# A change to a kernel

A Trainium2 kernel in raw Bass. Each change is traced through the code before it is run; then its result is given, and at the end why.

## The inputs

From the reference program:

~~~python
D_MODEL = 1024
BATCH = 1
SEQ = 256
DEPTH = 1
SSD_INNER = 2 * D_MODEL
SSD_HEAD_DIM = 64
SSD_HEADS = SSD_INNER // SSD_HEAD_DIM
SSD_GROUPS = 8
SSD_HEADS_PER_GROUP = SSD_HEADS // SSD_GROUPS
SSD_STATE = 128
SSD_CONV = 4
SSD_CHUNK = 128
SSD_CONV_DIM = SSD_INNER + 2 * SSD_GROUPS * SSD_STATE
SC_WIDTH = D_MODEL
SC_KERNEL = 3
N_EXPERTS = 64
TOP_K = 8
N_EXPERT_GROUPS = 8
TOPK_EXPERT_GROUPS = 4
D_EXPERT = 256
ROUTED_SCALE = 2.5
MOE_BLOCK = 128
LN_EPS = 1e-5
RMS_EPS = 1e-5
ALPHA = (2.0 * DEPTH) ** 0.25
BETA = (8.0 * DEPTH) ** -0.25
_IN_SIZES = (SSD_INNER, SSD_CONV_DIM, SSD_HEADS, SC_WIDTH, SC_WIDTH, SC_WIDTH, D_MODEL, D_MODEL)
IN_COLS = int(sum(_IN_SIZES))
IN_SPLITS = [int(v) for v in np.cumsum(_IN_SIZES)[:-1]]
DEPTH_2 = 2
HEAD_DIM = 64
FOX_HEADS = 8
FOX_WIDTH = FOX_HEADS * HEAD_DIM
POOL_GROUPS = 4
POOL_WINDOWS = (2, 4, 8, 16)
POOL_WIDTH = D_MODEL - FOX_WIDTH
POOL_GROUP_DIM = POOL_WIDTH // POOL_GROUPS
Q_BLOCK = 128
DECAY_LORA = 64
def setup_inputs(seed=0):
    out = dict(first_inputs(seed))
    for name, value in second_inputs(seed + 1).items():
        if name != "x":
            out[name + "_2"] = value
    return out
def setup_inputs(seed=0):
    import zlib
    import numpy as np
    out = dict(_drawn_inputs(seed))
    spreads = {}
    factors = {'ssd_conv_b': 8.0,
     'ssd_D': 7.569,
     'ssd_norm_w': 2.861,
     'hy_q_gain_2': 4.024,
     'hy_k_gain_2': 4.089,
     'rw_k_k_2': 6.462,
     'rw_ln_b_2': 6.932}
    for name, (base, spread) in spreads.items():
        noise = np.random.default_rng([zlib.crc32(name.encode()), seed]).standard_normal(out[name].shape)
        drawn = base * np.exp(spread * noise) if base else spread * noise
        out[name] = __import__('jax').numpy.asarray(drawn.astype(out[name].dtype))
    for name, factor in factors.items():
        out[name] = (out[name] * factor).astype(out[name].dtype)
    return out
~~~

## The kernel

This version passes the check below. Parts that the changes do not touch are left out, as marked.

~~~python
from contextlib import ExitStack
import numpy as np
import concourse.bass as bass
from concourse import mybir
from concourse.alu_op_type import AluOpType as ALU
ACT = mybir.ActivationFunctionType
F32 = mybir.dt.float32
F32R = mybir.dt.float32r
BF16 = mybir.dt.bfloat16
I32 = mybir.dt.int32
AX = mybir.AxisListType.X
P = 128
T = 256
D = 1024
ALPHA = 2.0 ** 0.25
TILE = 128
SLOT = 16 * TILE
RING = 7
NARROW = 4
RING_KB = 10
HI_KB = RING_KB + 8 * RING
HIS = 3
AREA = HI_KB + 8 * HIS
N_EXPERTS = 64
FIXED = 5
# ... lines 26 to 31 left out
        self.flag, self.limit, self.after, self.items, self.adds = flag, limit, after, [], 0
# ... lines 33 to 37 left out
        self.flags = None
    def into(self):
        return self.open[-1].items if self.open else self.items
    def do(self, after, emit):
        count = self.side if self.open else self.main
        for b in self.open:
            b.adds += 1
        count.count += 1
        self.into().append((tuple(flat(after)), emit, count, 1))
        return (count, count.count)
# ... lines 48 to 51 left out
    def load_flags(self, after, row):
        self.flags = (tuple(flat(after)), row)
        self.items.append(("flags",))
    def branch(self, flag, limit, after=()):
# ... lines 56 to 86 left out
    def act(self, after, out, in_, func=ACT.Copy, **kw):
        return self.do(after, lambda e: e.activation(out, in_, func, **kw))
    def tt(self, after, out, a, b, op):
        return self.do(after, lambda e: e.tensor_tensor(out, a, b, op=op))
    def ts(self, after, out, a, s1, op0, s2=None, op1=ALU.bypass, **kw):
        return self.do(after, lambda e: e.tensor_scalar(out, a, s1, s2, op0=op0, op1=op1, **kw))
    def stt(self, after, out, a, s, b, op0, op1):
        return self.do(after, lambda e: e.scalar_tensor_tensor(out, a, s, b, op0=op0, op1=op1))
    def copy(self, after, out, a):
        return self.do(after, lambda e: e.tensor_copy(out, a))
    def recip(self, after, out, a):
        return self.do(after, lambda e: e.reciprocal(out, a))
    def fill(self, after, out, value):
        return self.do(after, lambda e: e.memset(out, value))
    def mm(self, after, *calls):
        def emit(e):
            for out, lhsT, rhs, start, stop in calls:
                ins = e.matmul(out, lhsT, rhs, start=start, stop=stop, skip_group_check=True)
            return ins
        return self.do(after, emit)
    def tr(self, after, ident, *calls):
        def emit(e):
            for out, in_ in calls:
                n = in_.shape[0]
                ins = e.transpose(out, in_, ident[0:n, 0:n])
            return ins
        return self.do(after, emit)
# ... lines 114 to 121 left out
        self.t, self.free = t, []
# ... lines 123 to 126 left out
        self.index, self.key, self.tiles, self.split = index, key, tiles, split
        self.done = []
class Core:
    def __init__(self, nc, ctx, ins):
# ... lines 131 to 139 left out
        self.banks = [Bank(ctx.enter_context(nc.psum_tensor(f"ps{i}", [P, 512], F32))) for i in range(8)]
# ... lines 141 to 145 left out
    def buf(self, name, kb, shape, dt=F32):
        n = 1
        for s in shape[1:]:
            n *= s
        assert kb * 1024 + n * (2 if dt == BF16 else 4) <= 212800, (name, kb)
        return self.nc.alloc_sbuf_tensor_at(name, list(shape), dt, offset=self.base + int(kb * 1024))
    def load(self, out, in_, after=(), queue=None):
# ... lines 153 to 184 left out
class Stream:
    def __init__(self, core, plan, wts, experts):
        self.core, self.experts = core, experts
        self.order, self.order_ready, self.regs = None, [], None
# ... lines 189 to 194 left out
        self.lo = [core.buf(f"wlo{i}", kb, [P, SLOT], F32R) for i, kb in enumerate(at[:RING])]
        self.hi = [core.buf(f"whi{i}", HI_KB + 8 * i, [P, SLOT], F32R) for i in range(HIS)]
        self.before = [()] * len(at)
# ... lines 198 to 231 left out
    def find(self, key):
        return next(s for s in self.slots if s.key == key)
# ... lines 234 to 242 left out
    def issue_expert(self, s, free):
        _, place, part, group = s.key
# ... lines 245 to 257 left out
        else:
            waits = lambda: [free(), self.order_ready]
            self.core.sp.append((waits, sorted_))
    def split(self, s, engine=None):
        core, last = self.core, s.hi_prev
        engine = engine or self.lo_engines[s.index % len(self.lo_engines)]
        s.lo = self.lo[s.place]
        a = core.act.act([s.landed, last.done if last else []], s.hi[:, 0:s.n], s.raw[:, 0:s.n])
        b = engine.tt([a], s.lo[:, 0:s.n], s.raw[:, 0:s.n], s.hi[:, 0:s.n].bitcast(F32), ALU.subtract)
        s.ready = [a, b]
    def take(self, key):
        s = self.slots[self.next]
        assert s.key == key, (s.key, key)
        self.next += 1
        self.issue(s.index + len(self.raw))
        self.look(s, self.lead - self.late)
        return s
    def look(self, s, n):
        upto, left = s.index, n - (not s.split)
# ... lines 277 to 280 left out
    def ahead(self, upto, engine=None, now=None):
        while self.nready < min(upto, len(self.slots)):
            f = self.slots[self.nready]
            if f.split and now and not now.split and now.key[0] == "expert":
                break
            self.nready += 1
            if f.split:
                self.split(f, engine)
            else:
                f.ready = [f.landed]
# ... lines 291 to 295 left out
KINDS = dict(f=iter(FIXED_PAIRS), s=iter(SOLOS), p=iter(PAIRS), q=iter(QUADS))
GROUPS = [next(KINDS[k]) for k in "ffqsqsqsqpqsqssqsqsppppppppp"]
# ... lines 298 to 304 left out
C_CONVW = param("ssd_conv_w", 128)
# ... lines 306 to 309 left out
C_LN1G = param("ln1_g", 8)
C_LN1B = param("ln1_b", 8)
# ... lines 312 to 317 left out
C_EPS = param("eps", 4)
# ... lines 319 to 327 left out
C_KA = param("rw_k_a", 8)
C_RK = param("rw_r_k", 8)
NPAR = sum(k for _, k in PARAMS)
def plan():
    out = []
    def add(key, tiles, split=True):
        out.append((key, tiles, split))
    def pair(key, mat, m0, nk=8, split=True):
        add(key, [(mat, P * k, m0 + P * m) for k in range(nk) for m in range(2)], split)
    def rows(key, *r0):
# ... lines 338 to 351 left out
    for what, mat, m0 in (("sc_b", "w_in", 6176), ("sc_out", "w_sc_out", 0), ("gb", "w_in", 10272)):
        for i in range(4):
            pair((what, i), mat, m0 + 256 * i)
            j = {"sc_b": -4, "sc_out": 0, "gb": 4}[what] + i
            if j > 1:
                rows(("ada", 6 + j), *spare[j - 2])
    pair(("ga", 0), "w_in", 9248)
    rows(("ada", 14), *spare[6])
    for i in range(8):
        pair(("z", i), "w_in", 256 * i)
        if i < 5:
            rows(("ada", 15 + i), *spare[7 + i])
    for i in range(1, 4):
        pair(("ga", i), "w_in", 9248 + 256 * i)
    for i in range(8):
        add(("ssd_out", i), [("w_ssd_out", P * k, P * m) for k in range(8 * (i % 2), 8 * (i % 2) + 8) for m in (i - i % 2, i - i % 2 + 1)])
        if i % 2:
            rows(("ada", 20 + i // 2), *spare[12 + i // 2])
    for i in range(4):
        pair(("w_o", i), "w_o", 256 * i)
# ... lines 372 to 382 stand in the diff
        for half in range(2):
            add((key, half), [(mat, P * k, m0 + P * m) for k in range(4 * half, 4 * half + 4) for m in range(4)], split)
    def ffn(n):
        for m in range(22):
            add(("gate_up", n, m), [(f"{w}{n}", P * k, P * m) for k in range(8) for w in ("ffn_gate", "ffn_up")])
        tiles = [(f"ffn_down{n}", P * k, P * m) for m in range(8) for k in range(22)]
        for i in range(11):
            add(("down", n, i), tiles[16 * i:16 * i + 16])
# ... lines 391 to 400 left out
    for i, k0 in enumerate((4, 6, 0, 2)):
# ... lines 402 to 417 left out
def constants():
# ... lines 419 to 422 left out
    tri = (k[:, None] <= k[None, :]) * 1.0
# ... lines 424 to 429 left out
    bump = np.maximum(FIXED - e, 0) * 1000.0
    c["bump"] = np.broadcast_to(bump, (P, N_EXPERTS))
    c["own"] = np.stack([np.tile(bump, 2), np.tile(e, 2)], axis=1)
# ... lines 433 to 454 left out
def layer(S, keys, x, evac, banks, nk=8, steps=2, half=None):
    K = S.core
    hi, lo, ready = x
    mts = {}
    mine = {}
    for key in keys:
        tiles = list(enumerate(S.find(key).tiles))
        n = len(tiles) // 2
        mine[key] = tiles if half is None else tiles[n * half:n * (half + 1)]
        for _, (mat, _, m0) in mine[key]:
            mts.setdefault((mat, m0), len(mts))
    for key in keys:
        s = S.find(key) if half else S.take(key)
        nt = len(mine[key])
        for n, (t, (mat, k0, m0)) in enumerate(mine[key]):
            mt, k = mts[mat, m0], k0 // P
            pairno, odd = divmod(mt, 2)
            first, last = k == 0 and odd == 0, k == nk - 1
            if first:
                bank = banks[K.turn % len(banks)]
                K.turn += 1
            after = [s.ready if n == 0 else [], bank.free if first else [], ready[k]]
            o = bank[:, T * odd:T * (odd + 1)]
            w = slice(TILE * t, TILE * (t + 1))
            if s.split:
                tok = K.pe.mm(after, (o, s.hi[:, w], hi[:, k, :], first, False), (o, s.hi[:, w], lo[:, k, :], False, False),
                              (o, s.lo[:, w], hi[:, k, :], False, last))
            else:
                tok = K.pe.mm(after, (o, s.raw[:, w], hi[:, k, :], first, last))
            if n == nt - 1:
                s.done.append(tok)
            if last and (odd == 1 or mt == len(mts) - 1):
                bank.free = evac(pairno, bank, tok)
            if S.late and n == nt // 4:
                S.look(s, S.lead)
            if (n + 1) % max(1, nt // steps) == 0:
                yield
def weave(main, side, per, jobs=()):
    jobs = iter(jobs)
    for _ in main:
        for _ in range(per):
# ... lines 496 to 501 left out
    for _ in gen:
        for _ in range(n - 1):
# ... lines 504 to 508 left out
def drain(*gens):
    for gen in gens:
        for _ in gen:
            pass
def halves(ap):
    return ap.rearrange("p (i t) -> p i t", i=2)
def split_x(K, xh, xl, k, x32, after, eng=None):
    a = K.act.act(after, xh[:, k, :], x32)
    b = (eng or K.dve).tt([a], xl[:, k, :], x32, xh[:, k, :].bitcast(F32), ALU.subtract)
    return [a, b]
class InverseRoot:
    def __init__(self, K, bank, eps):
        self.K, self.bank, self.eps = K, bank, eps
        self.cols = K.buf(f"root{K.nroot}", 8 + K.nroot / 32, [P, 2])[:, :]
        K.nroot += 1
        self.early = K.act.act([K.t_par], self.cols[:, 0:1], K.par[:, C_EPS:C_EPS + 1], ACT.Sqrt)
    def add(self, ready, tile, first, last):
        b = self.bank
        self.done = self.K.pe.mm([ready, b.free if first else []], *[
            (b[:, i:i + 1], tile[:, P * i:P * (i + 1)], self.K.c["mean"][:, 0:1], first and i == 0, last) for i in range(2)])
# ... lines 529 to 533 left out
        K, b = self.K, self.bank
        t = K.act.act([self.done, self.early], self.cols, b[:, 0:2], ACT.Sqrt, bias=K.par[:, C_EPS + self.eps:C_EPS + self.eps + 1])
        b.free = [t]
        return K.dve.recip([t], self.cols, self.cols)
    def row(self, t):
        K, b = self.K, self.bank
        t = K.pe.mm([t, b.free], *[(b[:, P * i:P * (i + 1)], self.cols[:, i:i + 1].to_broadcast([P, P]), K.c["ident"][:, :], i == 0, True) for i in range(2)])
        return b[:, 0:T], t
def layer_norm(K, src, ready, sq, bm, bv, sq_free, out, dst=None, mean=None, gain=None):
    dst = dst or src
    made = []
    if mean:
        for j in range(8):
            made.append(K.dve.stt([ready[j], mean[2]], dst[:, j, :], src[:, j, :], mean[0], mean[1], ALU.subtract, ALU.subtract))
    else:
        for j in range(8):
            if gain:
                tg = K.pe.mm([ready[j], K.t_cst, gain[2].free if j == 0 else []], (gain[2][:, 0:T], K.par[:, gain[0] + j:gain[0] + j + 1].to_broadcast([P, P]),
                                                              src[:, j, :], j == 0, j == 7))
            t = K.pe.mm([ready[j], bm.free if j == 0 else [], K.t_cst],
                        (bm[:, 0:T], K.c["mean"][:, :], src[:, j, :], j == 0, j == 7))
        for j in range(8):
            made.append(K.dve.tt([t], dst[:, j, :], src[:, j, :], bm[:, 0:T], ALU.subtract))
        bm.free = [made]
    if gain:
        _, gmean, bg, tile, spare = gain
        a = K.dve.ts([t, gmean[1]], spare, bm[:, 0:T], gmean[0], ALU.mult)
        a = K.dve.stt([a, tg], tile, bg[:, 0:T], 1.0 / D, spare, ALU.mult, ALU.subtract)
        bm.free, bg.free = [made, a], [a]
    root = InverseRoot(K, bv, 0)
    root.squares(dst, made, sq, sq_free)
    r, t = root.row(root.columns())
    late = []
    for j in range(8):
        late.append((j, K.dve.tt([t], dst[:, j, :], dst[:, j, :], r, ALU.mult)))
        if j == 3 and gain:
            tg = K.dve.tt([a, t], tile, tile, r, ALU.mult)
        if j > 1:
            out(*late[j - 2])
    bv.free = [late[7][1]]
    out(*late[6])
    out(*late[7])
    return tg if gain else t
def modulation(K, S, i, share=False):
    s = S.take(("ada", i))
    sums, late = [], []
# ... lines 580 to 594 left out
        K.prod_free = [t]
# ... lines 596 to 599 left out
        K.mod_ready[j] = K.dve.stt([t, K.t_par], K.mod[:, j:j + 1], K.acc[:, j:j + 1], plus, K.par[:, C_BADA + j:C_BADA + j + 1], ALU.add, ALU.add)
def first_block(K, S):
    pe, act, dve, pool = K.pe, K.act, K.dve, K.pool
    B = K.banks
    A = AREA
# ... lines 605 to 611 left out
    K.csil = csil = K.buf("csil", A + 64, [P, D])
# ... lines 613 to 623 left out
    K.scr = K.buf("scr", A + 115, [P, D], BF16)
# ... lines 625 to 628 left out
    K.prod = K.buf("prod", A + 96, [P, D])
    K.prod_free, K.prod_also = [], []
    t_x = K.load(xf[:, :, :], K.ins["xT"].rearrange("p (j t) -> p j t", t=T))
    setup(K)
    par, t_par, ident = K.par, K.t_par, K.c["ident"]
    K.t_csil = K.load(csil[:, :], K.ins["c"].to_broadcast([P, D]))
    S.issue(1)
    t_mask = K.load(mask[:, :], K.cst("mask"), queue=act)
    K.t_csil = act.act([K.t_csil], csil[:, :], csil[:, :], ACT.Silu)
# ... lines 638 to 640 left out
    made = [dve.tt([t], xf[:, j, :], xf[:, j, :], B[0][:, 0:T], ALU.subtract) for j in range(8)]
    mods = [modulation(K, S, j, True) for j in range(8)]
    S.lead = 1
# ... lines 644 to 651 left out
    drain(mods[0])
    t_r = B[7].free = [dve.copy([t], rs[:, :], r)]
    h_ready = []
    for j in range(8):
# ... lines 656 to 661 left out
        if j < 7:
            drain(mods[j + 1])
# ... lines 664 to 666 left out
        tiles = [(B[m // 2][:, T * (m % 2):T * (m % 2 + 1)], slice(TILE * m, TILE * (m + 1))) for m in range(16)]
# ... lines 668 to 671 left out
        done = [pe.mm([s.ready], (o, s.lo[:, w], h_hi[:, j, :], False, j == 7)) for o, w in tiles]
# ... lines 673 to 675 left out
        B[i].free = [act.act([done[2 * i + 1], K.prod_free], ch[:, 2 * i:2 * i + 2, :], halves(B[i][:, :]))]
# ... lines 677 to 679 left out
        b.free = [dve.tt([done[9 + 2 * i], B[i].free], o, halves(b[:, :]), o, ALU.mult)]
# ... lines 681 to 706 left out
        t1 = dve.ts([t, ta], dA[:, :], d, K.small[0:32, 0:1], ALU.mult, -1.0, ALU.mult)
        t2 = dve.fill([t], z2, 0.0)
        t3 = dve.do([t1, t2], lambda e: e.tensor_tensor_scan(Acs[:, :], dA[:, :], z2, 0.0, ALU.add, ALU.add))
# ... lines 710 to 712 left out
        tt = pe.tr([t3, K.t_cst, b.free], ident,
                   *[(b[:, 32 * i:32 * (i + 1)], d[:, P * i:P * (i + 1)]) for i in range(2)],
                   *[(b[:, 64 + 32 * i:96 + 32 * i], Acs[:, P * i:P * (i + 1)]) for i in range(2)])
        t4 = dve.copy([tt], dtT[:, :, :], b[:, 0:64].rearrange("p (i h) -> p i h", i=2))
        t5 = dve.copy([tt], AcsT[:, :, :], b[:, 64:128].rearrange("p (i h) -> p i h", i=2))
        b.free = [t4, t5]
# ... lines 719 to 721 left out
    drain(layer(S, ["dt"], h, evac_dt, dense, steps=1))
    late = []
    def silu_late():
        for made, o, t in late:
# ... lines 726 to 747 left out
    drain(side)
    drain(layer(S, [("xs", i) for i in range(8)], h, conv(xs, 0, xs_made), dense))
# ... lines 750 to 842 left out
    def jobs(n, later=0, share=True):
# ... lines 844 to 846 left out
        for _ in range(later):
            yield lambda: None
        yield lambda: next(m)
        yield lambda: (next(m), drain(last))
# ... lines 851 to 891 left out
    drain(side)
# ... lines 893 to 896 left out
    K.prod, K.prod_also = K.buf("prod2", A + 44, [P, D]), y_made
# ... lines 898 to 920 left out
    def roots(n):
        o, b = r8[:, 4 * n:4 * n + 4, :], ms[n]
        t = act.act([st["ms"], y_made], o, b[:, 0:8].rearrange("p (g i) -> p g i", i=2), ACT.Sqrt, scale=4.0, bias=par[:, C_EPS:C_EPS + 1])
        b.free = [t]
# ... lines 925 to 927 left out
    def norm_y(groups):
        def lo(f, i, a):
# ... lines 930 to 950 left out
    for g in range(8):
        if g < 5:
            more = jobs(15 + g)
        else:
            more = [lambda: roots(0), lambda: (next(st["mod"]), drain(st["mod"]))] if g == 5 else []
# ... lines 956 to 960 left out
    drain(side)
# ... lines 962 to 964 left out
    drain(side)
# ... lines 966 to 981 left out
    sq1 = K.buf("sq1", A + 32, [P, 8, T])
    x1 = K.buf("x1", A + 40, [P, 8, T])
    setup_late(K)
    t_xa = K.load(xa[:, :, :], K.ins["xT"].rearrange("p (j t) -> p j t", t=T), after=[y_ready], queue=act)
    for i in range(4):
        weave(layer(S, [("ssd_out", 2 * i), ("ssd_out", 2 * i + 1)], (y_hi, y_lo, y_ready), evac_ssd(i), dense, nk=16), (), 0, jobs(20 + i, 1, False))
    drain(st["mod"])
    t_xa = act.act([t_xa], xa[:, :, :], xa[:, :, :], ACT.Copy, scale=ALPHA)
    v_ready = []
    def evac_o(pairno, bank, done):
        for i in range(2):
            j = 2 * pairno + i
# ... lines 994 to 1015 stand in the diff
    iota = K.c["iota"]
# ... lines 1017 to 1036 stand in the diff
        w = s.raw[:, P * (k // 2) + 64 * (k % 2):P * (k // 2) + 64 * (k % 2) + 64]
        t = pe.mm([s.ready, h2_ready[k], b.free if k == 0 else []],
                  *[(b[:, 64 * i:64 * (i + 1)], h2[:, k, P * i:P * (i + 1)], w, k == 0 and i == 0, k == 7) for i in range(2)])
    s.done.append(t)
    sig = K.buf("sig", R, [P, 2, 64])
    bi = K.buf("bi", R + 0.5, [P, 2, 64])
    bm = K.buf("bm", R + 1, [P, 2, 64])
    mr = K.buf("mr", R + 1.5, [P, 2, 64])
# ... lines 1045 to 1050 left out
    gsum = K.buf("gsum", R + 3.6875, [P, 2])
    M = K.buf("M", R + 4, [P, 2, 64], BF16)
    tri = K.buf("tri", R + 4.25, [P, P], BF16)
    ones = K.buf("ones", R + 4.5, [P, P], BF16)
    one_of = K.buf("one_of", R + 4.75, [64, 64], BF16)
    G = K.buf("G", R + 5, [P, 2, 64])
    Gs = K.buf("Gs", R + 5.5, [P, 2, 2, 64], F32R)
    rm = K.buf("rm", R + 6.5, [P, 2, 64])
    rmT = K.buf("rmT", R + 7, [64, T], BF16)
    flags = K.buf("flags", R + 7.5, [1, len(GROUPS)], I32)
    gc = K.buf("gc", R + 7.625, [P, 2])
    junk = K.buf("junk", R + 7.6875, [P, 8])
    order = K.buf("order", R + 7.75, [1, N_EXPERTS], I32)
    rmU = K.buf("rmU", R + 1.5, [P, 2, 64])
    kb = K.buf("kb", R + 2, [64, 64])
    tie = K.buf("tie", R + 2.25, [64, 64])
    Pi = K.buf("Pi", R + 2.5, [64, 64])
    Pib = K.buf("Pib", R + 2.75, [64, 64], BF16)
    rmTu = K.buf("rmTu", R + 3, [64, T], BF16)
    kc = K.buf("kc", R + 3.75, [64, 2])
    cb = K.buf("cb", R + 3.875, [64, 2], BF16)
    GT = K.buf("GT", R, [64, T])
    t_sig = act.act([t], sig[:, :, :], halves(b[:, 0:P]), ACT.Sigmoid)
    b.free = [t_sig]
    t = dve.copy([K.t_late], tri[:, :], K.c["tri"])
    t_bf = [t, dve.fill([], ones[:, :], 1.0), dve.copy([K.t_cst], one_of[:, :], ident[0:64, 0:64])]
    bias = K.c["router_bias"]
# ... lines 1078 to 1081 left out
    one = gs[:, :].unsqueeze(2).to_broadcast([P, 16, 8])
    for i in range(2):
        a = slice(8 * i, 8 * i + 8)
        other = gs[:, a].unsqueeze(1).to_broadcast([P, 8, 8])
        one = gs[:, a].unsqueeze(2).to_broadcast([P, 8, 8])
        t1 = dve.tt([t], eq[:, a, :], other, one, ALU.is_equal)
        t2 = dve.tt([t], gt[:, a, :], other, one, ALU.is_gt)
        t1 = dve.tt([t1], eq[:, a, :], eq[:, a, :], K.c["before"].rearrange("p (g h) -> p g h", g=8), ALU.mult)
        t3 = dve.tt([t1, t2], gt[:, a, :], gt[:, a, :], eq[:, a, :], ALU.add)
        t3 = dve.do([t3], lambda e, a=a: e.tensor_reduce(cnt[:, a], gt[:, a, :], AX, ALU.add))
        t3 = dve.ts([t3], cnt[:, a], cnt[:, a], 4.0, ALU.is_ge, -1e30, ALU.mult)
        c = cnt[:, a].unsqueeze(2).to_broadcast([P, 8, 8])
        t3 = dve.tt([t3], bm[:, i, :].rearrange("p (g h) -> p g h", g=8), bi[:, i, :].rearrange("p (g h) -> p g h", g=8), c, ALU.add)
        t3 = dve.do([t3], lambda e, i=i: e.max(out=mx[:, i, :], in_=bm[:, i, :]))
        t3 = dve.do([t3], lambda e, i=i: e.match_replace(out=mr[:, i, :], in_to_replace=mx[:, i, :], in_values=bm[:, i, :], imm_value=-2e30))
# ... lines 1097 to 1102 stand in the diff
        return [st["g"]]
    def evac_up(_, bank, done):
        t = dve.tt([done, st["g"]], hs[:, :, :], halves(bank[:, :]), hs[:, :, :], ALU.mult)
# ... lines 1106 to 1184 stand in the diff
    sg = K.buf("sg", A + 112, [P, T])
    hm = K.buf("hm", A + 113, [P, T])
    hmT = K.buf("hmT", A + 114, [P, 2, P])
# ... lines 1188 to 1200 stand in the diff
        for half in range(2):
            b = B[5 + half]
            t = pe.mm([made["P"], n_made, b.free, free[f"xg{q}"]],
                      *[(b[:, P * f:P * (f + 1)], n[:, i, 512 * half + P * f:512 * half + P * (f + 1)], Pm[:, q, i, :],
                         f == 0 and i == 0 and n is n_hi, False) for f in range(4) for i in range(2) for n in (n_hi, n_lo)])
            o, src = xg[:, q, 4 * half:4 * half + 4, :], b[:, :].rearrange("p (f s) -> p f s", f=4)
            out.append(act.act([t], o, src) if half == 0 else dve.copy([t], o, src))
            b.free = [out[-1]]
        made[f"xg{q}"] = out
    def places(g, j, q, z):
# ... lines 1211 to 1213 left out
        t = pe.mm([b.free, t_rm, made["P"], t_G, t_bf],
                  *[(b[w * e:w * (e + 1), 0:T], one_of[:, g[e]:g[e] + 1].to_broadcast([64, w]), rmT[:, :], True, True) for e in range(n)],
                  *[(b[:, T:T + 2 * n], Pm[:, q, i, :], Gs[:, i, :, g[0]:g[0] + n], False, i == 1) for i in range(2)])
# ... lines 1217 to 1222 left out
        b.free = [a, c]
        made[f"PT{z}"], made[f"gc{q}"] = a, c
    def up(b, q, ws):
        n = len(ws) // 2
        w = P // n
        for half in range(2):
            calls = []
            for k in range(4 * half, 4 * half + 4):
                for e in range(n):
                    calls.append((b[w * e:w * (e + 1), :], xg[:, q, k, w * e:w * (e + 1)],
                                  ws[n * half + e].raw[:, 512 * (k % 4):512 * (k % 4 + 1)], k == 0, k == 7))
            mine = ws[n * half:n * (half + 1)]
            t = pe.mm([b.free if half == 0 else [], made[f"xg{q}"], [s.ready for s in mine]], *calls)
            for s in mine:
                s.done.append(t)
        free[f"xg{q}"] = [t]
        made["up"] = t
# ... lines 1240 to 1242 left out
        b.free = free["sg"] = free[f"gc{q}"] = [t]
# ... lines 1244 to 1248 left out
        b.free = [t]
        made["hmT"] = t
    def down(q, ws):
        out, w = [], P // len(ws)
        for n in range(2):
            b, o = B[5 + n], slice(512 * n, 512 * (n + 1))
            t = pe.mm([b.free, made["hmT"], [s.ready for s in ws]],
                      *[(b[w * e:w * (e + 1), :], hmT[:, k, w * e:w * (e + 1)], s.raw[:, D * k + 512 * n:D * k + 512 * (n + 1)],
                         k == 0, k == 1) for k in range(2) for e, s in enumerate(ws)])
            a = act.act([t, free[f"y{q}"]], y_hi[:, q, o], b[:, :])
            a = dve.tt([a], y_lo[:, q, o], b[:, :], y_hi[:, q, o].bitcast(F32), ALU.subtract)
# ... lines 1260 to 1263 left out
        free["hmT"] = [t]
        made[f"y{q}"] = out
    def combine(q, z):
        calls = []
        for m in range(8):
            o = acc[m // 2][:, T * (m % 2):T * (m % 2 + 1)]
            for y in (y_hi, y_lo):
                calls.append((o, y[:, q, P * m:P * (m + 1)], PT[z], False, False))
# ... lines 1272 to 1285 stand in the diff
        if i:
            combine(r, r)
        turn(B[7])
        if then:
            gather(r)
            places(then, 0, r, r)
        wd = [S.take(("expert", p, 2, g)) for p in g]
        down(q, wd)
        flag = FLAGS.index(g)
        before = dict(free), [list(flat(b.free)) for b in B]
        for j in range(1, ROUNDS[len(g)]):
# ... lines 1297 to 1300 left out
            places(g, j, q, 2)
# ... lines 1302 to 1317 left out
    v_ready, x2_ready = [], []
# ... lines 1319 to 1322 left out
    def out_x2(j, t):
        x2_ready.append(act.act([t], x2[:, j, :], v3[:, j, :], ACT.Identity, bias=par[:, C_LN2B + j:C_LN2B + j + 1],
                                scale=par[:, C_LN2G + j:C_LN2G + j + 1]))
        if j % 2:
            norm.pair(j // 2, x2, x2_ready[j - 1:], after)
    after = [made["acc"]] + [s.done for s in S.user[RING:]]
# ... lines 1329 to 1331 left out
def layer_across(S, keys, x, evac, banks):
    K = S.core
    hi, lo, ready = x
    mine = [banks[(K.turn + i) % len(banks)] for i in range(2)]
    K.turn += 2
    for n, key in enumerate(keys):
        s = S.take(key)
        for q in range(4):
            k = 4 * n + q
            w = slice(512 * q, 512 * (q + 1))
            first, last = k == 0, k == 4 * len(keys) - 1
# ... lines 1343 to 1356 left out
    def __init__(self, K, total, sq, r=None, gain=None, hi=None, lo=None):
        self.K, self.total, self.sq, self.r, self.gain, self.hi, self.lo = K, total, sq, r, gain, hi, lo
        self.ready = [None] * 8
        self.done = []
    def pair(self, n, x, ready, after=(), eng=None):
        K = self.K
# ... lines 1363 to 1374 left out
        self.done = [t] if eng is K.pool else [self.done, t]
    def sums(self):
        o = self.total[:, 0, :]
        self.done = [self.K.pool.tt(self.done, o, o, self.total[:, 1, :], ALU.add)]
# ... lines 1379 to 1385 left out
        (row, t), cols = self.finish(bank, [self.total[:, 0, :]])
# ... lines 1387 to 1406 left out
def fox(K, S, x2, x2_ready, after, norm, out):
# ... lines 1408 to 1488 left out
    drain(layer(S, [("q", 0)], h, later(evac_qk(0)), dense), layer(S, ["hy_f"], h, later(evac_f), dense, steps=1))
# ... lines 1490 to 1589 left out
    drain(norm_qk)
# ... lines 1591 to 1647 left out
    drain(side)
    drain(project(2), project(3))
# ... lines 1650 to 1656 left out
def ffn(K, S, n, x, x_ready, norm, out, after=()):
# ... lines 1658 to 1696 left out
    for m in range(22):
        drain(layer(S, [("gate_up", n, m)], h, later(m), dense))
# ... lines 1699 to 1712 left out
    drain(layer(S, [("down", n, i) for i in range(11)], (m_hi, m_lo, m_ready), evac_down, dense, nk=22))
# ... lines 1714 to 1717 left out
def rwkv(K, S, x, x_ready, norm, out):
# ... lines 1719 to 1787 left out
    drain(mix("a"), mix("k"))
# ... lines 1789 to 1806 left out
    drain(layer(S, ["wa1"], product("w"), evac_lora(0, ACT.Tanh), dense, steps=1, half=0))
    drain(layer(S, ["wa1"], product("a"), evac_lora(1, ACT.Copy), dense, steps=1, half=1))
    t_low1 = last()
    drain(layer(S, ["wa2"], (lora, None, [low_made[0]]), evac_sig(lambda j: quads(sig[:, j, :]), C_W0, sig_made), dense, nk=1, steps=1, half=0))
    drain(layer(S, ["wa2"], (lora[:, 1:2, :], None, [low_made[1]]), evac_sig(lambda j: both(bk, j, 1, 1), C_A0, a_made), dense, nk=1, steps=1, half=1))
# ... lines 1812 to 1817 left out
    drain(mix("r"))
# ... lines 1819 to 1825 left out
    drain(halve("r", t_low1), mix("v"))
# ... lines 1827 to 1879 left out
    drain(layer(S, [("rw_k", 0)], product("k"), evac_k(0), dense))
# ... lines 1881 to 2161 left out
    drain(bonus_steps)
# ... lines 2163 to 2175 left out
    drain(levels, centered, more)
# ... lines 2177 to 2180 left out
    def fill(c, place):
        for gen, n in filler.get((c, place), ()):
            for _ in range(n):
                next(gen, None)
# ... lines 2185 to 2268 left out
    for half in range(2):
        drain(back[0][half], back[1][half])
# ... lines 2271 to 2278 left out
    drain(layer(S, [("rw_o", i) for i in range(4)], (o_hi, o_lo, o_ready), evac_out, B[0:4]))
# ... lines 2280 to 2423 left out
~~~

## The check

Each version is built for the chip and then run in the instruction-level simulator with its race detector on. The run must end, and the outputs must be finite and agree with the reference within bounds. A version can fail by a data race, a semaphore race, a deadlock, NaN or inf, wrong values, a read of memory that it has not written, or a refusal by the build. The simulator fills memory that was never written with NaN and refuses most reads of bytes that still belong to an earlier tile.

## Change 1, to the kernel above

~~~diff
--- before.py
+++ after.py
@@ -372,11 +372,12 @@
     add("router", [("w_router", P * k, 0) for k in range(4)], False)
     pair("sh_gate", "sh_gate", 0)
     pair("sh_up", "sh_up", 0)
-    add("sh_down", [("sh_down", P * k, P * m) for m in range(8) for k in range(2)])
     for group in GROUPS:
         for half in range(2):
             for p in group:
                 add(("expert", p, half, group), range(16), False)
+        if group == GROUPS[0]:
+            add("sh_down", [("sh_down", P * k, P * m) for m in range(8) for k in range(2)])
         for p in group:
             add(("expert", p, 2, group), range(16), False)
     def across(key, mat, m0, split=True):
@@ -994,22 +995,43 @@
             v_ready.append(dve.stt([done, t_xa, K.mod_ready[16 + j]], v[:, j, :], bank[:, T * i:T * (i + 1)],
                                    K.mod[:, 16 + j:17 + j], xa[:, j, :], ALU.mult, ALU.add))
         return v_ready[-2:]
-    gmean = K.buf("gmean", A + 61, [P, 2, T])
-    t = pe.mm([B[6].free], (B[6][:, 0:16], K.c["mean"][:, :], par[:, C_LN1G:C_LN1G + 16], True, True))
-    t_gb = dve.do([t], lambda e: e.tensor_reduce(K.small[:, 16:18], B[6][:, 0:16].rearrange("p (n j) -> p n j", n=2), AX, ALU.add))
-    B[6].free = [t_gb]
+    g, bias, scale = par[:, C_LN1G:C_LN1G + 8], par[:, C_LN1B:C_LN1B + 8], K.mod[:, 32:40]
+    weights = K.buf("ln_weights", A + 61, [P, 8, 2, 2])
+    b0 = K.buf("ln_b0", A + 61.125, [P, 8])
+    both = K.buf("ln_both", A + 61.25, [P, 8])
+    sums = K.buf("ln_sums", A + 61.375, [P, 2, 8])
+    three = K.buf("ln_three", A + 61.5, [P, 8, 3])
+    rows = K.buf("ln_rows", A + 62, [3, D])
+    b6 = B[6]
+    t = pe.mm([b6.free], (b6[:, 0:8], K.c["mean"][:, :], bias, True, True))
+    t = dve.do([t], lambda e: e.tensor_reduce(K.small[:, 17:18], b6[:, 0:8], AX, ALU.add))
+    b6.free = [t]
+    t = dve.ts([t], b0[:, :], bias, K.small[:, 17:18], ALU.subtract)
+    t = [t, dve.fill([K.ada_last], weights[:, :, 0, 0], 1.0 / D), dve.stt([t], weights[:, :, 0, 1], g, 1.0 / D, g, ALU.mult, ALU.mult),
+         dve.ts([t], weights[:, :, 1, 0], g, 1.0 / D, ALU.mult), dve.stt([t], weights[:, :, 1, 1], g, 1.0 / D, b0[:, :], ALU.mult, ALU.mult),
+         dve.tt([t, K.mod_ready[32:40]], three[:, :, 0], b0[:, :], scale, ALU.mult), dve.ts([], three[:, :, 1], scale, -1.0, ALU.mult),
+         dve.copy([K.mod_ready[24:32]], three[:, :, 2], K.mod[:, 24:32]), dve.tt([], both[:, :], g, scale, ALU.mult),
+         dve.tt([t], sums[:, 0, :], b0[:, :], b0[:, :], ALU.mult)]
+    t_ln = t
+    t = pe.mm([t, b6.free], (b6[:, 0:8], K.c["mean"][:, :], sums[:, 0, :], True, True))
+    t = dve.do([t], lambda e: e.tensor_reduce(K.small[:, 18:19], b6[:, 0:8], AX, ALU.add))
+    t_b2 = dve.ts([t], K.small[:, 18:19], K.small[:, 18:19], 1e-5, ALU.add)
+    b6.free = [t_b2]
+    for n in range(2):
+        bank = B[6 + n]
+        t = pe.tr([t_ln, bank.free], ident, *[(bank[0:3, P * j:P * (j + 1)], three[:, 4 * n + j, :]) for j in range(4)])
+        bank.free = [dve.copy([t], rows[:, 512 * n:512 * (n + 1)], bank[0:3, :])]
+    ln = dict(weights=weights, both=both, sums=sums, rows=rows, ready=[t_ln, t_b2, B[6].free, B[7].free])
+    bm = B[4]
     for i in range(4):
         drain(layer(S, [("w_o", i)], (m_hi, m_lo, m_ready), lambda _, b, d, i=i: evac_o(i, b, d), dense))
+        for j in range(max(0, 2 * i - 2), 2 * i if i < 3 else 8):
+            t = pe.mm([v_ready[j], bm.free if j == 0 else []], (bm[:, 0:T], K.c["mean"][:, :], v[:, j, :], j == 0, j == 7))
     for i in range(RING, RING + 4):
         S.before[i] = m_ready
     S.late = 0
-    x1_ready = []
-    def out_x1(j, t):
-        x1_ready.append(act.act([t], x1[:, j, :], v[:, j, :], ACT.Identity, bias=par[:, C_LN1B + j:C_LN1B + j + 1],
-                                scale=par[:, C_LN1G + j:C_LN1G + j + 1]))
-    t = layer_norm(K, v, v_ready, sq1, B[3], B[4], [], out_x1, gain=(C_LN1G, (K.small[:, 16:17], t_gb), B[5], gmean[:, 0, :], gmean[:, 1, :]))
-    return x1, x1_ready, (K.small[:, 17:18], gmean[:, 0, :], [t, t_gb])
-def moe(K, S, x1, x1_ready, x1_mean, norm):
+    return v, t, ln
+def moe(K, S, v, t_mean, ln, norm):
     pe, act, dve = K.pe, K.act, K.dve
     B, A, R = K.banks, AREA, AREA + 56
     par, ident = K.par, K.c["ident"]
@@ -1017,20 +1039,62 @@
     h2 = K.buf("h2", A, [P, 8, T])
     h2_hi = K.buf("h2_hi", A + 8, [P, 8, T], F32R)
     h2_lo = K.buf("h2_lo", A + 48, [P, 8, T], F32R)
-    v2 = K.buf("v2", A + 24, [P, 8, T])
     sq2 = K.buf("sq2", A + 32, [P, 8, T])
+    x1 = K.buf("x1", A + 40, [P, 8, T])
     n_hi = K.buf("n_hi", A + 16, [P, 2, D], F32R)
     n_lo = K.buf("n_lo", A + 32, [P, 2, D], F32R)
-    hs = K.buf("hs", A + 100, [P, 2, T])
-    hs_hi = K.buf("hs_hi", A + 102, [P, 2, T], F32R)
-    hs_lo = K.buf("hs_lo", A + 104, [P, 2, T], F32R)
+    hs = K.buf("hs", A + 112, [P, 2, T])
+    hs_hi = K.buf("hs_hi", A + 65, [P, 2, T], F32R)
+    hs_lo = K.buf("hs_lo", A + 115, [P, 2, T], F32R)
+    weights, sums = ln["weights"], ln["sums"]
+    cols = K.buf("ln_cols", AREA + 61.6875, [P, 2, 3])
+    roots = K.buf("ln_roots", AREA + 61.75, [P, 2, 4])
+    rows = K.buf("ln_rows2", A + 66, [3, T])
+    bm, bs = B[4], B[5]
+    for j in range(8):
+        t_d = dve.tt([t_mean], v[:, j, :], v[:, j, :], bm[:, 0:T], ALU.subtract)
+        t = act.act([t_d], sq2[:, j, :], v[:, j, :], ACT.Square)
+        calls = [(bs[:, 4 * i + 2 * n:4 * i + 2 * n + 2], x[:, j, P * i:P * (i + 1)], weights[:, j, n, :], j + n + i == 0, j == 7)
+                 for n, x in enumerate((sq2, v)) for i in range(2)]
+        t = pe.mm([t, ln["ready"], bs.free if j == 0 else []], *calls)
+    bm.free = [t_d]
+    s3 = sums[:, :, 0:4]
+    t = dve.copy([t, ln["ready"]], s3, bs[:, 0:8].rearrange("p (i n) -> p i n", i=2))
+    bs.free = [t]
+    var, gg, m, gb = (sums[:, :, n] for n in range(4))
+    r, r1, rr, w = (roots[:, :, n] for n in range(4))
+    t_r = act.act([t], r, var, ACT.Sqrt, bias=par[:, C_EPS:C_EPS + 1])
+    a = dve.tt([t], w, m, m, ALU.mult)
+    a = dve.tt([a], gg, gg, w, ALU.subtract)
+    t_r = dve.recip([t_r], r, r)
+    a = dve.tt([a, t_r], gg, gg, r, ALU.mult)
+    a = dve.stt([a], gg, gb, 2.0, gg, ALU.mult, ALU.add)
+    a = dve.tt([a], gg, gg, r, ALU.mult)
+    a = act.act([a], r1, gg, ACT.Sqrt, bias=K.small[:, 18:19])
+    early = act.act([t_r], K.small[:, 20:21], K.small[:, 18:19], ACT.Sigmoid)
+    balpha = K.buf("ln_balpha", AREA + 61.875, [P, 8])
+    t_alpha = dve.ts([], balpha[:, :], par[:, C_LN1B:C_LN1B + 8], ALPHA, ALU.mult)
+    t_one = dve.fill([], cols[:, :, 2], 1.0)
+    a = dve.recip([a], cols[:, :, 0], r1)
+    t_rr = dve.tt([a], rr, r, cols[:, :, 0], ALU.mult)
+    a = dve.tt([t_rr], cols[:, :, 1], rr, m, ALU.mult)
+    br, bt = B[6], B[7]
+    t_rr = pe.mm([t_rr, br.free], *[(br[:, P * i:P * (i + 1)], roots[:, i, 2:3].to_broadcast([P, P]), ident[:, :], i == 0, True) for i in range(2)])
+    t = pe.tr([a, t_one, bt.free], ident, *[(bt[0:3, P * i:P * (i + 1)], cols[:, i, :]) for i in range(2)])
+    t_rows = act.act([t], rows[:, :], bt[0:3, 0:T])
+    bt.free = [t_rows]
     h2_ready, h2_split = [], []
-    def out_h2(j, t):
-        t = act.act([t, K.mod_ready[32 + j], K.mod_ready[24 + j]], h2[:, j, :], v2[:, j, :], ACT.Identity,
-                    scale=K.mod[:, 32 + j:33 + j], bias=K.mod[:, 24 + j:25 + j])
+    for j in range(8):
+        b, o = B[j // 2], slice(T * (j % 2), T * (j % 2 + 1))
+        t = pe.mm([t_rows, b.free if j % 2 == 0 else []], (b[:, o], ln["rows"][:, P * j:P * (j + 1)], rows[:, :], j % 2 == 0, True))
+        a = dve.stt([t_rr], h2[:, j, :], v[:, j, :], ln["both"][:, j:j + 1], br[:, 0:T], ALU.mult, ALU.mult)
+        t = dve.tt([a, t], h2[:, j, :], h2[:, j, :], b[:, o], ALU.add)
         h2_ready.append(t)
-        h2_split.append(split_x(K, h2_hi, h2_lo, j, h2[:, j, :], [t]))
-    layer_norm(K, x1, x1_ready, sq2, B[3], B[4], [], out_h2, dst=v2, mean=x1_mean)
+        if j % 2:
+            b.free = [t]
+    br.free = [a]
+    for j in range(8):
+        h2_split.append(split_x(K, h2_hi, h2_lo, j, h2[:, j, :], [h2_ready[j]]))
     s = S.take("router")
     b = B[7]
     for k in range(8):
@@ -1097,6 +1161,7 @@
         t_M = dve.tt([t3], M[:, i, :], mr[:, i, :], bm[:, i, :], ALU.is_lt)
     two = [B[5], B[6]]
     hs_ready = []
+    S.ahead(S.find("sh_down").index + 1)
     st = {}
     def evac_gate(_, bank, done):
         st["g"] = act.act([done], hs[:, :, :], halves(bank[:, :]), ACT.Silu)
@@ -1106,79 +1171,19 @@
         for i in range(2):
             hs_ready.append(split_x(K, hs_hi, hs_lo, i, hs[:, i, :], [t]))
         return [t]
-    drain(layer(S, ["sh_gate"], (h2_hi, h2_lo, h2_split), evac_gate, two))
-    drain(layer(S, ["sh_up"], (h2_hi, h2_lo, h2_split), evac_up, two))
-    S.before[RING + 4] = S.before[RING + 5] = [hs_ready]
-    b = B[7]
-    t = pe.mm([b.free, t_bf, t_M], (b[:, 0:64], tri[:, :], M[:, 0, :], True, True),
-              (b[:, 64:P], ones[:, :], M[:, 0, :], False, False), (b[:, 64:P], tri[:, :], M[:, 1, :], False, True),
-              *[(b[0:64, P:P + 64], ones[:, 0:64], M[:, i, :], False, i == 1) for i in range(2)],
-              *[(b[0:64, P + 64:P + 65], M[:, i, :], ones[:, 0:1], False, i == 1) for i in range(2)])
-    own = K.c["own"]
-    t1 = dve.tt([t], kb[:, :], b[0:64, P:P + 64], K.c["bump"][0:64, :], ALU.add)
-    t2 = dve.tt([t], kc[:, 0:1], b[0:64, P + 64:P + 65], own[0:64, 0:1], ALU.add)
-    t3 = dve.copy([t], cb[:, 0:1], b[0:64, P + 64:P + 65])
-    t4 = dve.copy([K.t_late], cb[:, 1:2], own[0:64, 1:2])
-    t_rm = dve.tt([t], rmU[:, :, :], halves(b[:, 0:P]), M[:, :, :], ALU.mult)
-    b.free = [t1, t2, t3, t_rm]
-    t1 = dve.stt([t1, t2], tie[:, :], kb[:, :], kc[:, 0:1], K.c["upto"][0:64, :], ALU.is_equal, ALU.mult)
-    t1 = dve.stt([t1], kb[:, :], kb[:, :], kc[:, 0:1], tie[:, :], ALU.is_gt, ALU.add)
-    t1 = dve.do([t1], lambda e: e.tensor_reduce(kc[:, 1:2], kb[:, :], AX, ALU.add))
-    t_Pi = dve.ts([t1, K.t_late], Pi[:, :], iota[0:64, 0:64], kc[:, 1:2], ALU.is_equal)
-    t_Pib = dve.copy([t_Pi], Pib[:, :], Pi[:, :])
     n_made = []
     for i in range(2):
         for q in range(2):
-            b = two[q]
+            b = B[2 * i + q]
             t = pe.tr([b.free, h2_ready], ident, *[(b[:, P * f:P * (f + 1)], h2[:, 4 * q + f, P * i:P * (i + 1)]) for f in range(4)])
             o = slice(512 * q, 512 * (q + 1))
             t1 = act.act([t], n_hi[:, i, o], b[:, :])
             t2 = dve.tt([t1], n_lo[:, i, o], b[:, :], n_hi[:, i, o].bitcast(F32), ALU.subtract)
             b.free = [t2]
             n_made.append(t2)
-    b = B[4]
-    t = pe.mm([b.free, t_Pib, t3, t4], (b[0:1, 0:64], cb[:, 1:2], Pib[:, :], True, True), (b[0:1, 64:P], cb[:, 0:1], Pib[:, :], False, True))
-    t1 = dve.copy([t], order[:, :], b[0:1, 0:64])
-    S.order, S.order_ready = order, [t1]
-    t2 = dve.copy([t], K.small[0:1, 0:64], b[0:1, 64:P])
-    b.free = [t1, t2]
-    t1 = [dve.do([t2], lambda e, f=f, n=n, o=o: e.tensor_reduce(flags[:, o], K.small[0:1, f].rearrange("p (g e) -> p g e", e=n), AX, ALU.max))
-          for f, n, o in ((slice(0, 4), 2, slice(0, 2)), (slice(4, 12), 1, slice(2, 10)), (slice(12, 32), 2, slice(10, 20)),
-                          (slice(32, 64), 4, slice(20, 28)))]
-    for q in (pe, act, dve):
-        q.load_flags(t1, flags[:, :])
-    b = B[7]
-    t = pe.tr([b.free, t_rm], ident, *[(b[0:64, P * i:P * (i + 1)], rmU[:, i, :]) for i in range(2)])
-    t_rm = dve.copy([t], rmTu[:, :], b[0:64, 0:T])
-    b.free = [t_rm]
-    t = pe.mm([b.free, t_Pib], *[(b[:, 64 * i:64 * (i + 1)], rmTu[:, P * i:P * (i + 1)], Pib[:, :], i == 0, True) for i in range(2)],
-              (b[0:64, P:P + T], Pib[:, :], rmTu[:, :], False, True))
-    t1 = dve.copy([t], rm[:, :, :], halves(b[:, 0:P]))
-    t2 = dve.copy([t], rmT[:, :], b[0:64, P:P + T])
-    b.free = t_rm = [t1, t2]
-    t = dve.tt([t_M], G[:, :, :], sig[:, :, :], M[:, :, :], ALU.mult)
-    t = dve.do([t], lambda e: e.tensor_reduce(gsum[:, :], G[:, :, :], AX, ALU.add))
-    t = dve.recip([t], gsum[:, :], gsum[:, :])
-    t = [dve.ts([t], G[:, i, :], G[:, i, :], gsum[:, i:i + 1], ALU.mult, 2.5, ALU.mult) for i in range(2)]
-    b = B[4]
-    t = pe.tr([b.free, t], ident, *[(b[0:64, P * i:P * (i + 1)], G[:, i, :]) for i in range(2)])
-    t = dve.copy([t], GT[:, :], b[0:64, 0:T])
-    b.free = [t]
-    t = pe.mm([t, t_Pi], *[(b[:, 64 * i:64 * (i + 1)], GT[:, P * i:P * (i + 1)], Pi[:, :], i == 0, True) for i in range(2)])
-    t = dve.copy([t], Gs[:, :, 0, :], halves(b[:, 0:P]))
-    t_G = dve.tt([t], Gs[:, :, 1, :], halves(b[:, 0:P]), Gs[:, :, 0, :].bitcast(F32), ALU.subtract)
-    b.free = [t_G]
-    s = S.take("sh_down")
-    for n, (_, k0, m0) in enumerate(s.tiles):
-        m, k = m0 // P, k0 // P
-        o = B[m // 2][:, T * (m % 2):T * (m % 2 + 1)]
-        wh, wl = s.hi[:, P * n:P * (n + 1)], s.lo[:, P * n:P * (n + 1)]
-        first = k == 0 and m % 2 == 0
-        t_acc = pe.mm([s.ready, hs_ready[k], B[m // 2].free if first else []],
-                      (o, wh, hs_hi[:, k, :], first, False), (o, wh, hs_lo[:, k, :], False, False),
-                      (o, wl, hs_hi[:, k, :], False, False))
-    s.done.append(t_acc)
-    t_x1 = act.act([h2_ready], x1[:, :, :], x1[:, :, :], ACT.Copy, scale=ALPHA)
+    drain(layer(S, ["sh_gate"], (h2_hi, h2_lo, h2_split), evac_gate, two))
+    drain(layer(S, ["sh_up"], (h2_hi, h2_lo, h2_split), evac_up, two))
+    S.before[RING + 4] = S.before[RING + 5] = [hs_ready]
     Pm = K.buf("Pm", A + 108, [P, 2, 2, P], F32R)
     PT = [K.buf("PT", A + 110, [P, 2, T], F32R)[:, q, :] for q in range(2)] + [K.buf("PT2", A + 64, [P, T], F32R)[:, :]]
     xg = K.buf("xg", A + 100, [P, 2, 8, P])
@@ -1188,13 +1193,13 @@
     y_hi = K.buf("ye_hi", A + 24, [P, 2, D], F32R)
     y_lo = K.buf("ye_lo", A, [P, 2, D], F32R)
     acc = B[0:4]
-    free = {"xg0": [t_acc], "xg1": [t_acc], "y0": [n_made], "y1": [n_made]}
+    free = {"xg0": [], "xg1": [], "sg": [hs_ready], "hm": [hs_ready]}
     made = {}
     def onehot(g, j, q):
         n = len(g)
         w = P // n
-        made["P"] = dve.tt([t_rm, K.t_late, free.get(f"P{q}")], Pm[:, q, :, :].rearrange("p i (e s) -> p i e s", e=n),
-                           rm[:, :, g[0]:g[0] + n].unsqueeze(3).to_broadcast([P, 2, n, w]),
+        made["P"] = dve.tt([made["rm"], K.t_late, free.get(f"P{q}")], Pm[:, q, :, :].rearrange("p i (e s) -> p i e s", e=n),
+                           made["places"][:, :, g[0]:g[0] + n].unsqueeze(3).to_broadcast([P, 2, n, w]),
                            iota[:, w * j:w * (j + 1)].unsqueeze(1).unsqueeze(1).to_broadcast([P, 2, n, w]), ALU.is_equal)
     def gather(q):
         out = []
@@ -1272,14 +1277,85 @@
         t = pe.mm([made[f"y{q}"], made[f"PT{z}"]], *calls)
         free[f"y{q}"] = free[f"PT{z}"] = [t]
         made["acc"] = t
+    b = B[7]
+    t = pe.mm([b.free, t_bf, t_M], (b[:, 0:64], tri[:, :], M[:, 0, :], True, True),
+              (b[:, 64:P], ones[:, :], M[:, 0, :], False, False), (b[:, 64:P], tri[:, :], M[:, 1, :], False, True),
+              *[(b[0:64, P:P + 64], ones[:, 0:64], M[:, i, :], False, i == 1) for i in range(2)],
+              *[(b[0:64, P + 64:P + 65], M[:, i, :], ones[:, 0:1], False, i == 1) for i in range(2)])
+    own = K.c["own"]
+    t_rm = dve.tt([t], rmU[:, :, :], halves(b[:, 0:P]), M[:, :, :], ALU.mult)
+    made["rm"], made["places"] = t_rm, rmU
     onehot(GROUPS[0], 0, 0)
+    t1 = dve.tt([t], kb[:, :], b[0:64, P:P + 64], K.c["bump"][0:64, :], ALU.add)
+    t2 = dve.tt([t], kc[:, 0:1], b[0:64, P + 64:P + 65], own[0:64, 0:1], ALU.add)
+    t3 = dve.copy([t], cb[:, 0:1], b[0:64, P + 64:P + 65])
+    t4 = dve.copy([K.t_late], cb[:, 1:2], own[0:64, 1:2])
+    b.free = [t1, t2, t3, t_rm]
+    t1 = dve.stt([t1, t2], tie[:, :], kb[:, :], kc[:, 0:1], K.c["upto"][0:64, :], ALU.is_equal, ALU.mult)
+    t1 = dve.stt([t1], kb[:, :], kb[:, :], kc[:, 0:1], tie[:, :], ALU.is_gt, ALU.add)
+    t1 = dve.do([t1], lambda e: e.tensor_reduce(kc[:, 1:2], kb[:, :], AX, ALU.add))
+    t_Pi = dve.ts([t1, K.t_late], Pi[:, :], iota[0:64, 0:64], kc[:, 1:2], ALU.is_equal)
+    t_Pib = dve.copy([t_Pi], Pib[:, :], Pi[:, :])
     gather(0)
+    t = pe.mm([b.free, t_Pib, t3, t4], (b[0:1, 0:64], cb[:, 1:2], Pib[:, :], True, True), (b[0:1, 64:P], cb[:, 0:1], Pib[:, :], False, True))
+    t1 = dve.copy([t], order[:, :], b[0:1, 0:64])
+    S.order, S.order_ready = order, [t1]
+    t2 = dve.copy([t], K.small[0:1, 0:64], b[0:1, 64:P])
+    b.free = [t1, t2]
+    t1 = [dve.do([t2], lambda e, f=f, n=n, o=o: e.tensor_reduce(flags[:, o], K.small[0:1, f].rearrange("p (g e) -> p g e", e=n), AX, ALU.max))
+          for f, n, o in ((slice(0, 4), 2, slice(0, 2)), (slice(4, 12), 1, slice(2, 10)), (slice(12, 32), 2, slice(10, 20)),
+                          (slice(32, 64), 4, slice(20, 28)))]
+    for q in (pe, act, dve):
+        q.load_flags(t1, flags[:, :])
+    bq = B[0]
+    t = pe.mm([bq.free], *[(bq[:, P * i:P * (i + 1)], roots[:, i, 0:1].to_broadcast([P, P]), ident[:, :], i == 0, True) for i in range(2)])
+    t_x1 = []
+    for j in range(8):
+        a = dve.stt([t], x1[:, j, :], v[:, j, :], par[:, C_LN1G + j:C_LN1G + j + 1], bq[:, 0:T], ALU.mult, ALU.mult)
+        t_x1.append(act.act([a, t_alpha], x1[:, j, :], x1[:, j, :], ACT.Identity, bias=balpha[:, j:j + 1], scale=ALPHA))
+    bq.free = [a]
+    free["y0"] = free["y1"] = [n_made, h2_split, t_x1]
+    wu = [S.take(("expert", p, half, GROUPS[0])) for half in range(2) for p in GROUPS[0]]
+    up(B[4], 0, wu)
+    b = B[7]
+    t = pe.tr([b.free, t_rm], ident, *[(b[0:64, P * i:P * (i + 1)], rmU[:, i, :]) for i in range(2)])
+    t_rm = dve.copy([t], rmTu[:, :], b[0:64, 0:T])
+    b.free = [t_rm]
+    t = pe.mm([b.free, t_Pib], *[(b[:, 64 * i:64 * (i + 1)], rmTu[:, P * i:P * (i + 1)], Pib[:, :], i == 0, True) for i in range(2)],
+              (b[0:64, P:P + T], Pib[:, :], rmTu[:, :], False, True))
+    t1 = dve.copy([t], rm[:, :, :], halves(b[:, 0:P]))
+    t2 = dve.copy([t], rmT[:, :], b[0:64, P:P + T])
+    b.free = t_rm = [t1, t2]
+    t = dve.tt([t_M], G[:, :, :], sig[:, :, :], M[:, :, :], ALU.mult)
+    t = dve.do([t], lambda e: e.tensor_reduce(gsum[:, :], G[:, :, :], AX, ALU.add))
+    t = dve.recip([t], gsum[:, :], gsum[:, :])
+    t = [dve.ts([t], G[:, i, :], G[:, i, :], gsum[:, i:i + 1], ALU.mult, 2.5, ALU.mult) for i in range(2)]
+    b = B[1]
+    t = pe.tr([b.free, t], ident, *[(b[0:64, P * i:P * (i + 1)], G[:, i, :]) for i in range(2)])
+    t = dve.copy([t], GT[:, :], b[0:64, 0:T])
+    b.free = [t]
+    t = pe.mm([t, t_Pi], *[(b[:, 64 * i:64 * (i + 1)], GT[:, P * i:P * (i + 1)], Pi[:, :], i == 0, True) for i in range(2)])
+    t = dve.copy([t], Gs[:, :, 0, :], halves(b[:, 0:P]))
+    t_G = dve.tt([t], Gs[:, :, 1, :], halves(b[:, 0:P]), Gs[:, :, 0, :].bitcast(F32), ALU.subtract)
+    b.free = [t_G]
+    made["rm"], made["places"] = t_rm, rm
+    s = S.take("sh_down")
+    for n, (_, k0, m0) in enumerate(s.tiles):
+        m, k = m0 // P, k0 // P
+        o = B[m // 2][:, T * (m % 2):T * (m % 2 + 1)]
+        wh, wl = s.hi[:, P * n:P * (n + 1)], s.lo[:, P * n:P * (n + 1)]
+        first = k == 0 and m % 2 == 0
+        t_acc = pe.mm([s.ready, hs_ready[k], B[m // 2].free if first else []],
+                      (o, wh, hs_hi[:, k, :], first, False), (o, wh, hs_lo[:, k, :], False, False),
+                      (o, wl, hs_hi[:, k, :], False, False))
+    s.done.append(t_acc)
     places(GROUPS[0], 0, 0, 0)
     for i, g in enumerate(GROUPS):
         q, r = i % 2, 1 - i % 2
         then = GROUPS[i + 1] if i + 1 < len(GROUPS) else None
-        wu = [S.take(("expert", p, half, g)) for half in range(2) for p in g]
-        up(B[4], q, wu)
+        if i:
+            wu = [S.take(("expert", p, half, g)) for half in range(2) for p in g]
+            up(B[4], q, wu)
         if then:
             onehot(then, 0, r)
         middle(B[4], q)
~~~

### Trace

1. Hunks in order.
 - Plan: `sh_down` moves behind the four gate/up slots of `GROUPS[0]`.
 - End of first block: the `gmean` setup and `layer_norm` go. New `ln_*` buffers at A+61..66 are filled by DVE, PE uses B[6] and B[7], and the mean of `v` accumulates in B[4].
 - `moe` head: both norms are folded, with `cols`, `roots`, `balpha` and `rows2`. `hs`, `hs_hi` and `hs_lo` move to A+112, A+65 and A+115, and `x1` becomes a moe buffer at A+40.
 - Before the shared layers: `S.ahead` for `sh_down`. Routing code and `sh_down` move later; `n_made` moves to B[0..3].
 - `free` changes, and `onehot` changes to `made["rm"]` and `made["places"]`.
 - Tail: `onehot`, `gather` and `up` of group 0 run before `rm`, `G`, `Gs` and `sh_down`; `t_x1` is rebuilt from `v`.

2. Plan order against takes. Takes run `sh_gate`, `sh_up`, four experts, `sh_down`, then the part-2 slots in the loop. `GROUPS[0]` is a pair, so 2 halves × 2 experts = 4. `take` asserts the key, and the `if i:` guard skips a second take. The order agrees.

3. Algebra of the folded norm. `bs` columns 4i..4i+3 hold mean v², mean g²v², mean gv and mean g·b0·v. The code forms r·(r·(gg−m²)+2gb)+mean(b0²)+1e-5, the variance of r·g·v−r·m+b0 (b0 has zero mean). Rows [b0·scale, −scale, shift] meet columns [r1, rr·m, 1], and `both`·v·rr adds the rest. For `x1`, ALPHA·(g·v·r)+ALPHA·b follows from `scale=ALPHA` and `balpha`. The values are right.

4. PSUM flags. In `bs` only `j + n + i == 0` starts, so the later columns find clear bits and overwrite; the Trainium skill's PSUM page allows that for disjoint columns. In the h2 loop, `j % 2 == 0` starts each of B[0..3], and the odd half overwrites on clear bits. `bq` and `br` start at i == 0 only. All legal.

5. New operands. Each `tensor_tensor` or `stt` has at most one PSUM input (`bm`, `br`, `b` or `bq`). `weights` as an F32 moving operand is [128,2] and its output is 128 partitions. `rows` with K=3 contracts partitions 0..2 on both sides. Legal.

6. Does `hs_hi` (A+65..67) collide with `rows` (A+62..66) or `rows2` (A+66..67)? The PE reads both in the h2 loop. `evac_up` writes `hs_hi` after the later sh_up matmuls, which depend on `h2_split`. Ordered. `PT2` is A+64..65, clear of `hs_hi`. `hs_lo` ends at A+117, as the old `scr` did. `csil` (A+64..68) under `rows` is covered by `K.ada_last` in the fill that enters `t_ln`.

7. `sg` and `hm` (A+112, A+113) lie on `hs`: `free` gives both `[hs_ready]`. Their reads in `middle` are left out, so nothing is concluded there.

8. Is `v` safe from `y_hi`, and h2 from `y_lo`? `free["y0"] = free["y1"] = [n_made, h2_split, t_x1]`, and `down` makes ACT wait for `free`. DVE's `y_lo` write waits for that ACT write, and the down matmul follows the sh layers on PE, whose matmuls end in program order. Closed.

9. `S.ahead(... "sh_down" ...)` places an ACT copy waiting on `s.landed` before `evac_gate`. Does the DMA depend on later ACT work? The places are in left-out lines; the printed lines show no cycle, since the first experts are fixed pairs and sh_gate's matmuls need only earlier splits.

10. Now the R area, R = A+56. `G` = R+5 → A+61..61.5, over `weights`, `b0`, `both` and `sums`. `Gs` = R+5.5, [P,2,2,64] F32R = 1024 B → A+61.5..62.5, over `three`, `cols`, `roots`, `balpha` and part of `rows`. Each needs its last reader to be ordered before the overwrite.
 - `weights`: PE reads in the bs loop, waited by DVE at `s3`. Done.
 - `both`: DVE's own stt. DVE is strict FIFO, and later DVE instructions wait on PE work that needed `h2_ready`. Done.
 - `three`, `cols`, `rows`: PE reads, followed by PE tokens that DVE waits for.
 - `roots`: the last read is the `bq` matmul; DVE's stt waits on it.

11. `balpha`: A+61.875, 32 bytes. The offset in `Gs` is 0.375 KiB = 384 B = element 96, that is `Gs[:, 0, 1, 32:40]`. Its readers are eight ACT instructions: `act.act([a, t_alpha], x1[:, j, :], ..., bias=balpha[:, j:j + 1], scale=ALPHA)`. The overwriter is DVE: `t_G = dve.tt([t], Gs[:, :, 1, :], ...)`. Does anything make `t_G` wait for those ACT reads?

12. Follow the waits back from `t_G`. It waits for `dve.copy` into `Gs[:, :, 0, :]`, which waits for the B[1] matmul, which waits for `GT` (DVE) and `t_Pi` (DVE). `GT` waits for the B[1] transpose: `b.free` is `n_made`'s `t2` (DVE), and `t` is G on DVE. Earlier on PE stand the `rmTu` transposes and matmuls on B[7], whose waits are all DVE. Before them is `up`: B[4].free is `[t_d]`, `made["xg0"]`, and the expert `s.ready` tokens, which are DMA landings.

13. `made["xg0"]` holds one ACT token, the half-0 copy in `gather(0)`. `gather(0)` is issued before the `t_x1` loop, so that token says nothing about the later ACT instructions. The DVE instructions between the loop and `t_G` wait on PE, DVE or `t_M`; none takes an ACT token. `bq.free = [a]` is DVE only. In the printed lines `t_x1` tokens enter only `free["y0"]` and `free["y1"]`, used in `down`, after `t_G`.

14. Could a weight split between them supply an ACT token (`engine.tt([a], ...)`)? The four expert takes call `look`, but `ahead` breaks when `f.split` and `now` is an expert slot, and `sh_down` was already split by the earlier `S.ahead`. Experts only set `f.ready`. Part of `look` is left out, yet the printed `break` blocks this path. So the ACT reads and the DVE write stay unordered.

15. The old code had no ACT reader of these bytes at this place: `x1` was scaled with no bias operand. The remaining tail (`rm`, `rmT`, `sh_down` into B[0..3] with `B[m // 2].free`) shows waits on every bank.

16. In time the last ACT read probably precedes `t_G` by a margin, since `up` and several transposes lie between, so values would likely be right. That is distance, not a wait. Forecast: the race detector should report `balpha` (ACT read) against `Gs` (DVE write). The doubt is whether an unseen line orders them.

Verdict before the run: it fails with a data race (chance of passing: 27 in 100).

### Result

The version failed with a data race.

~~~text
PsumBankConflict: PSUM bank conflict (core 0): DVE READ(ps0) and the earlier PE WRITE(ps0) both use PSUM bank 0, partitions 0-31, and nothing orders them: the earlier instruction is PE instruction #3176 and engine DVE is only synchronized with PE instructions through #3175.
Prior Instruction I-5441 :  PE Matmult out=[dt.float32@ps0_set+256:[[512, 128], [1, 256]]] in=[dt.float32@ln_rows2_142_set:[[256, 3], [1, 256]], dt.float32@ln_rows_125_set+128:[[1024, 3], [1, 128]]] start_tensor_calc=False stop_tensor_calc=True tile_size=(32, 128) tile_position=(0, 0)  update:S[s_pe]++1
Current Instruction I-23858 : DVE TensorTensor wait:S[s_pe]>=1190 out=[dt.float32@h2_130_set:[[2048, 128], [1, 256]]] in=[dt.float32@h2_130_set:[[2048, 128], [1, 256]], dt.float32@ps0_set:[[512, 128], [1, 256]]] op=AluOpType.add  update:S[s_dve]++1
~~~

## Trying a fix

The DVE instruction is the h2 loop's `dve.tt` for j=0: it reads `ps0` columns 0..255 after waiting only for its own matmul, through PE #3175. PE #3176 is the j=1 matmul, whose `ps0_set+256` output and `ln_rows_125_set+128` operand match. For odd j the change passes `[]`, so PE may write the second half while DVE reads the first; disjoint columns still share a bank. A repair must finish both writes before either read. Issuing the pair in one `pe.mm` gives both readers that token, and `b.free` keeps guarding bank reuse. B[0..3] all have the slip. Steps 11 to 14 also found a separate hazard: eight ACT reads of `balpha` against `t_G`'s write to `Gs`; `t_G` needs the `t_x1` tokens.

~~~diff
--- before.py
+++ after.py
@@ -1087,7 +1087,8 @@
     for j in range(8):
         b, o = B[j // 2], slice(T * (j % 2), T * (j % 2 + 1))
-        t = pe.mm([t_rows, b.free if j % 2 == 0 else []], (b[:, o], ln["rows"][:, P * j:P * (j + 1)], rows[:, :], j % 2 == 0, True))
+        if j % 2 == 0:
+            t_pair = pe.mm([t_rows, b.free], *[(b[:, T * i:T * (i + 1)], ln["rows"][:, P * (j + i):P * (j + i + 1)], rows[:, :], i == 0, True) for i in range(2)])
         a = dve.stt([t_rr], h2[:, j, :], v[:, j, :], ln["both"][:, j:j + 1], br[:, 0:T], ALU.mult, ALU.mult)
-        t = dve.tt([a, t], h2[:, j, :], h2[:, j, :], b[:, o], ALU.add)
+        t = dve.tt([a, t_pair], h2[:, j, :], h2[:, j, :], b[:, o], ALU.add)
         h2_ready.append(t)
         if j % 2:
@@ -1337,5 +1338,5 @@
     t = pe.mm([t, t_Pi], *[(b[:, 64 * i:64 * (i + 1)], GT[:, P * i:P * (i + 1)], Pi[:, :], i == 0, True) for i in range(2)])
     t = dve.copy([t], Gs[:, :, 0, :], halves(b[:, 0:P]))
-    t_G = dve.tt([t], Gs[:, :, 1, :], halves(b[:, 0:P]), Gs[:, :, 0, :].bitcast(F32), ALU.subtract)
+    t_G = dve.tt([t, t_x1], Gs[:, :, 1, :], halves(b[:, 0:P]), Gs[:, :, 0, :].bitcast(F32), ALU.subtract)
     b.free = [t_G]
     made["rm"], made["places"] = t_rm, rm
~~~

Each bank receives both halves before DVE reads either, and the pair's single start flag still precedes the second half's overwrite on clear bits. The `t_x1` wait points to ACT work issued earlier, which itself needs only earlier DVE and PE work, so it should add no cycle. Buffers and matmul values are unchanged. The main risk is another hidden fault, likely around the moved `hs` buffers or the weight slots, whose placing rests on left-out lines; the odds therefore stay moderate. Chance of passing: 66 in 100.

The patched version passed the check.

The pass confirms that the patched version meets the check in the simulator; it was not run on a chip. The shared `pe.mm` cures the bank fault in all four banks, and gives up the overlap of a bank's second matmul with the DVE read of its first half. The `t_x1` wait makes DVE wait for ACT before `t_G`. No run tested that hunk alone, so neither the `balpha` race nor its cure is proven. The sentence above that a repair must finish both writes before either read is too strict: the odd half's matmul could instead wait for the even half's `dve.tt`.

## Why change 1 failed

The rule that decides the case is in the message, and the Trainium skill's PSUM page states it too: access is guarded by bank × quadrant, not by address. A start flag settles what a matmul does to the old contents; it orders no engine after another.

Before the change this loop did not exist. `layer_norm` read PSUM after its row sums were complete, and `InverseRoot.row` wrote both halves of its row in one `pe.mm`, whose token the DVE multiplications waited for. The matmul that `mm` returns is its last one, and matmuls complete in program order, so such a token covers both writes.

The fault also matters on silicon when the two accesses overlap in time: the PSUM page measured a TensorE write with a VectorE read at disjoint columns of one bank × quadrant raising `PSUM_COLLISION`, with mostly wrong read data.

The trace in hindsight. A data race was forecast, but by another cause: steps 11 to 14 blamed `balpha` under `Gs`. The run stopped at `ps0`, in the h2 loop that step 4 tested for start flags and not for a DVE read beside the second half's write.

Step 3 is false in "[r1, rr·m, 1]": `dve.recip([a], cols[:, :, 0], r1)` makes the first column 1/r1.

The `balpha` arithmetic recounts: 0.375 KiB = 384 bytes = element 96 = `Gs[:, 0, 1, 32:40]`, and no printed wait of the failing version orders the ACT reads before `t_G`. That race is likely real, but no run showed it: the failing run did not report it, and the patched version adds the wait on `t_x1`. Step 14 rests partly on left-out `look` lines, step 9 on left-out lines that give the slots' places and issue their DMAs.

To carry over. When one loop fills two column halves of a PSUM bank, on the same partitions, by separate matmuls and reads each half as it comes, check that the first half's reader also waits for the second half's write, or that write for the reader; different columns do not separate them.
